# A change to a kernel

A Trainium2 kernel in raw Bass. Each change is traced through the code before it is run; then its result is given, and at the end why.

## The inputs

From the reference program:

~~~python
D_MODEL = 1024
BATCH = 1
SEQ = 512
DEPTH = 2
DEC_BATCH = 8
DEC_SEQ = 4
PAST_LEN = 2048
PAGE_SIZE = 128
HEAD_DIM = 64
D_A = D_MODEL // 2
D_B = D_MODEL // 2
N_HEADS_B = D_B // HEAD_DIM
CONV_A = 3
D_C = D_MODEL
CONV_C = 31
D_FF = ((8 * D_MODEL // 3 + 127) // 128) * 128
CONV_FFN = 3
Q_BLOCK = 128
N_EVEN = (DEPTH + 1) // 2
N_ODD = DEPTH // 2
EPS = 1e-6
D_IN0 = 3 * D_A + 3 * D_B + N_HEADS_B
kernel_name = 'hybrid_shortconv_fox_conformer_convffn_step'
_drawn_inputs = setup_inputs
def setup_inputs(seed: int = 0) -> dict:
    key = jax.random.key(seed)
    ks = jax.random.split(key, 32)
    n_pages = PAST_LEN // PAGE_SIZE
    n_used = DEC_BATCH * n_pages
    n_pool = n_used + n_used // 4
    def nrm(k, shape, scale):
        return jax.random.normal(k, shape, jnp.float32) * scale
    return {
        'x_prompt': nrm(ks[0], (BATCH, SEQ, D_MODEL), 1.0),
        'x_sample': nrm(ks[1], (DEC_BATCH, DEC_SEQ, D_MODEL), 1.0),
        'cache_k': nrm(ks[2], (N_EVEN, n_pool, PAGE_SIZE, N_HEADS_B, HEAD_DIM), 1.0),
        'cache_v': nrm(ks[3], (N_EVEN, n_pool, PAGE_SIZE, N_HEADS_B, HEAD_DIM), 1.0),
        'cache_logf': jax.nn.log_sigmoid(3.0 + nrm(ks[4], (N_EVEN, n_pool, PAGE_SIZE, N_HEADS_B), 1.0)),
        'page_table': jax.random.permutation(ks[5], n_pool)[:n_used].reshape(DEC_BATCH, n_pages).astype(jnp.int32),
        'state_conv_a': nrm(ks[6], (N_EVEN, DEC_BATCH, CONV_A - 1, D_A), 1.0),
        'state_conv_c': nrm(ks[7], (N_ODD, DEC_BATCH, CONV_C - 1, D_C), 1.0),
        'state_ffn': nrm(ks[8], (DEPTH, DEC_BATCH, CONV_FFN - 1, D_FF), 1.0),
        'norm_mix0': 1.0 + nrm(ks[9], (N_EVEN, D_MODEL), 0.02),
        'w_in0': nrm(ks[10], (N_EVEN, D_MODEL, D_IN0), D_MODEL ** -0.5),
        'b_forget': 3.0 + nrm(ks[11], (N_EVEN, N_HEADS_B), 0.1),
        'conv_a_w': nrm(ks[12], (N_EVEN, CONV_A, D_A), CONV_A ** -0.5),
        'q_norm': 1.0 + nrm(ks[13], (N_EVEN, HEAD_DIM), 0.02),
        'k_norm': 1.0 + nrm(ks[14], (N_EVEN, HEAD_DIM), 0.02),
        'w_out0': nrm(ks[15], (N_EVEN, D_A + D_B, D_MODEL), (D_A + D_B) ** -0.5),
        'norm_mix1': 1.0 + nrm(ks[16], (N_ODD, D_MODEL), 0.02),
        'w_pw1': nrm(ks[17], (N_ODD, D_MODEL, 2 * D_C), D_MODEL ** -0.5),
        'b_pw1': nrm(ks[18], (N_ODD, 2 * D_C), 0.02),
        'conv_c_w': nrm(ks[19], (N_ODD, CONV_C, D_C), CONV_C ** -0.5),
        'conv_c_b': nrm(ks[20], (N_ODD, D_C), 0.02),
        'ln_c_g': 1.0 + nrm(ks[21], (N_ODD, D_C), 0.02),
        'ln_c_b': nrm(ks[22], (N_ODD, D_C), 0.02),
        'w_pw2': nrm(ks[23], (N_ODD, D_C, D_MODEL), D_C ** -0.5),
        'norm_ffn': 1.0 + nrm(ks[24], (DEPTH, D_MODEL), 0.02),
        'w_up': nrm(ks[25], (DEPTH, D_MODEL, 2 * D_FF), D_MODEL ** -0.5),
        'conv_ffn_w': nrm(ks[26], (DEPTH, CONV_FFN, D_FF), CONV_FFN ** -0.5),
        'w_down': nrm(ks[27], (DEPTH, D_FF, D_MODEL), D_FF ** -0.5),
    }
def setup_inputs(seed=0):
    import zlib
    import numpy as np
    out = dict(_drawn_inputs(seed))
    spreads = {}
    factors = {'q_norm': 8.0,
     'k_norm': 2.933,
     'b_pw1': 2.722,
     'conv_c_b': 3.29,
     'ln_c_g': 5.359,
     'ln_c_b': 6.418}
    for name, (base, spread) in spreads.items():
        noise = np.random.default_rng([zlib.crc32(name.encode()), seed]).standard_normal(out[name].shape)
        drawn = base * np.exp(spread * noise) if base else spread * noise
        out[name] = __import__('jax').numpy.asarray(drawn.astype(out[name].dtype))
    for name, factor in factors.items():
        out[name] = (out[name] * factor).astype(out[name].dtype)
    return out
~~~

## The kernel

This version passes the check below. Parts that the changes do not touch are left out, as marked.

~~~python
from contextlib import ExitStack, contextmanager
import concourse.bass as bass
from concourse import mybir
F32 = mybir.dt.float32
F32R = mybir.dt.float32r
I32 = mybir.dt.int32
ALU = mybir.AluOpType
ACT = mybir.ActivationFunctionType
AX = mybir.AxisListType
ds = bass.ds
P = 128
D = 1024
DC = D // P
TP = 512
NB, NT = 8, 4
TS = NB * NT
T = TP + TS
HT = T // 2
NH, HD = 8, 64
PG = 16
# ... lines 21 to 23 left out
HALF = (12, 10)
CA, CF, CC = 3, 3, 31
# ... lines 26 to 28 left out
KS = 8
# ... lines 30 to 32 left out
FT = 2 + 2 * NB
# ... lines 34 to 36 left out
    def tick(self):
        self.local += 1
        return self.now()
    def now(self):
        at = self.base + self.local
        return at if self.i is None else self.i * self.per + at
    @contextmanager
    def loop(self, eng, start, end, per):
        self.base += self.local - start * per
        self.local = 0
        with eng.Fori(start, end) as i:
            self.i, self.per = i, per
            yield i
        assert self.local == per, (self.local, per)
        self.base += end * per
        self.local, self.i, self.per = 0, None, 0
# ... lines 53 to 55 left out
        self.turns, self.tiles, self.per_group = turns, tiles, per_group
# ... lines 57 to 67 left out
    rows = [("qkv", 3, DC, 1), ("gates", 3, DC, 1), ("out", 2, DC, 1)]
# ... lines 69 to 71 left out
    for name, turns, tiles, per in rows:
# ... lines 73 to 77 left out
    at, rows = 0, {}
# ... lines 79 to 81 left out
        rows[name] = (at, n)
# ... lines 83 to 91 left out
def build(nc, a, o):
    ph = plan()
    order = list(ph.values())
    prow, n_rows = param_rows()
    with ExitStack() as ctx:
        sem = lambda name: ctx.enter_context(nc.semaphore(name))
        top = [SCRATCH]
        def place(name, shape, dt, at=None):
            size = 4
            for n in shape[1:]:
                size *= n
            if at is None:
                at = top[0]
                top[0] += (size + 31) // 32 * 32
            assert at + size <= 229344, name
            return nc.alloc_sbuf_tensor_at(name, shape, dt, offset=at), at
        CH = T * 4
        x, _ = place("x", [P, DC, T], F32)
        xa_h, xa_at = place("xa_h", [P, DC, T], F32R)
        xa_l, _ = place("xa_l", [P, DC, T], F32R)
        h_h, hh_at = place("h_h", [P, HALF[0], T], F32R)
# ... lines 113 to 116 left out
        ident, _ = place("ident", [P, P], F32)
        ones, _ = place("ones", [P, P], F32)
        head_ones, _ = place("head_ones", [P, P], F32)
        causal, _ = place("causal", [P, P], F32)
        later, _ = place("later", [P, P], F32)
        params, _ = place("params", [P, n_rows], F32)
        r_all, _ = place("r_all", [P, T], F32)
        ssum, ss_at = place("ssum", [P, T], F32)
        sq, sq_at = place("sq", [P, 2, T], F32)
        tmp, tmp_at = place("tmp", [P, 2, T], F32)
        base = top[0]
        x_rows, _ = place("x_rows", [P, 5, D], F32, hh_at)
        p_rows, _ = place("p_rows", [P, 4, P], F32, hh_at + 5 * D * 4)
        qkv, _ = place("qkv", [P, 12, T], F32)
# ... lines 131 to 137 stand in the diff
        nbias, _ = place("nbias", [TS, NB, NH, NT], F32)
        small, _ = place("small", [P, 224], F32)
        fw, _ = place("fw", [P, DC, NH], F32)
        fw_h, _ = place("fw_h", [P, DC, NH], F32R)
        fw_l, _ = place("fw_l", [P, DC, NH], F32R)
        ext_a, _ = place("ext_a", [P, 4, NB, CA - 1 + NT], F32)
        tail_a, _ = place("tail_a", [P, 4, FT], F32)
        lf_row, _ = place("lf_row", [P, 5, NH], F32)
        m1, gmax, diag = small[:, 0:32], small[0:32, 32:33], small[0:32, 64:96]
        p_sum, rec = small[:, 96:128], small[:, 128:160]
# ... lines 148 to 150 left out
        rmax, rsum, rinv = small[:, 204:208], small[:, 208:212], small[:, 212:216]
        k_pg, _ = place("k_pg", [P, KS, 4 * P], F32, xa_at)
        cb, _ = place("cb", [P, NH, TP], F32, xa_at + KS * 2048)
        v_pg, _ = place("v_pg", [P, PG, 4 * P], F32, wh_at)
        u4, _ = place("u4", [P, 4, T], F32, hh_at + 8 * CH)
        g4, _ = place("g4", [P, 4, T], F32, hl_at + 8 * CH)
        lf_pg, _ = place("lf_pg", [P, D], F32, kt_at)
        lf_k, _ = place("lf_k", [P, NH * NB, PG], F32, kt_at + 4096)
        suf, _ = place("suf", [P, NH * NB, PG], F32, vt_at)
        pgix, _ = place("pgix", [P, 1], I32, vt_at + 4096)
        fz, _ = place("fz", [NH, T], F32, kt_at)
        fe, _ = place("fe", [NH, T], F32, kt_at + CH)
        seg, _ = place("seg", [NH, T], F32, kt_at + 2 * CH)
        cmask, _ = place("cmask", [NH, 2, TP], F32, kt_at)
        logf, _ = place("logf", [NH, T], F32, vt_at)
        cum, _ = place("cum", [NH, T], F32, vt_at + CH)
# ... lines 167 to 173 stand in the diff
        q_s, _ = place("q_s", [P, TP], F32, ss_at + 4096)
        k_s, _ = place("k_s", [P, TP], F32, ss_at + 6144)
        v_s, _ = place("v_s", [P, 4, P], F32, ss_at + 8192)
        top[0] = base
        gate, _ = place("gate", [P, 2, T], F32)
        cv, _ = place("cv", [P, 2, T], F32)
        sl, _ = place("sl", [P, 2, T], F32)
        sr, sr_at = place("sr", [P, 2, T], F32)
        ext_f, _ = place("ext_f", [P, FC, NB, CF - 1 + NT], F32)
        tail_f, _ = place("tail_f", [P, FC, FT], F32)
        f_row, fr_at = place("f_row", [FT, DFF], F32)
        yc, yc_at = place("yc", [P, DC, T], F32)
        y_row, _ = place("y_row", [P, 2, D], F32, yc_at)
        ua, _ = place("ua", [P, 2, T], F32, base)
        u, _ = place("u", [P, 2, T], F32, base + 2 * CH)
        sg, _ = place("sg", [P, 2, T], F32, base + 4 * CH)
        prod, _ = place("prod", [P, TS, CC], F32, sr_at)
        ext_c, _ = place("ext_c", [P, DC, NB, CC - 1 + NT], F32, hh_at + 8 * CH)
        c_row, _ = place("c_row", [4 * (CC - 1), 2, D], F32, hl_at + 8 * CH)
        tail_c, _ = place("tail_c", [P, DC, UT], F32, fr_at)
        u_row, _ = place("u_row", [UT, D], F32, fr_at + 4096)
        pair = [nc.alloc_psum_tensor(f"pair{n}", [P, 2, 512], F32) for n in range(2)]
        psum_s = nc.alloc_psum_tensor("psum_s", [P, 2, 512], F32)
        bank = [nc.alloc_psum_tensor(f"bank{n}", [P, 512], F32) for n in range(2)]
        pb = [pair[0][:, 0, :], pair[0][:, 1, :], pair[1][:, 0, :], pair[1][:, 1, :]]
# ... lines 199 to 210 left out
        s_dve = sem("dve_step")
        s_ya, s_cv, s_sl, s_sr, s_hhi, s_hlo = (sem(n) for n in (
            "y_a", "conv", "silu", "silu_r", "h_high", "h_low"))
        s_out, s_rowdma, s_aout = sem("written"), sem("row_written"), sem("a_written")
        s_misc, s_miscd = sem("short"), sem("short_read")
        s_suf, s_fz, s_fe, s_cum, s_cm, s_cbp, s_cb = (sem(n) for n in (
            "later_pages", "forget_in", "forget_ln", "cum", "c_masked", "c_spread", "c_copied"))
        s_qsq, s_hv, s_hrt, s_qk, s_tail = (sem(n) for n in ("qk_squares", "qk_var", "qk_root", "qk_normed", "tail"))
        s_k = [sem(f"k{n}") for n in range(KS)]
        s_v = [sem(f"v{n}") for n in range(PG)]
        s_tr, s_kt, s_sp, s_sc, s_sev = (sem(n) for n in (
            "page_turned", "page_copied", "page_scored", "batch_scored", "scores_read"))
# ... lines 223 to 228 stand in the diff
        s_rows, s_rowsd = sem("rows_turned"), sem("rows_read")
        s_fst, s_fstd = sem("state_turned"), sem("state_read")
        s_sig, s_u, s_ux, s_mu, s_xc, s_ty, s_s32 = (sem(n) for n in (
            "u_sig", "u", "u_kept", "mean", "centred", "scaled", "swish"))
# ... lines 233 to 235 left out
        par = lambda name, k: params[:, ds(k + prow[name][0], 1)]
        R = {}
# ... lines 238 to 252 left out
        def turns(eng, phase, body, peel=0):
# ... lines 254 to 268 left out
        def _(sp):
# ... lines 270 to 316 left out
            sp.wait_ge(s_slab, ph["gates"].slab1)
            def page_ids(b):
                return nc.values_load_multi_w_load_instructions(a["page_table"][ds(b, 1), :],
                                                                engines=(mybir.EngineType.SP,), min_val=0,
                                                                max_val=NPOOL - 1)[1]
            def page(b, p, pid, cache, slots, done, first):
                place_, arrived = ((k_pg, s_k) if cache == "cache_k" else (v_pg, s_v))
                if not first:
# ... lines 325 to 335 stand in the diff
                sp.wait_ge(s_rowsd, R["kv"] + 2 * t + 2)
                out(o["p_v"][0, 0, t * P:(t + 1) * P].rearrange("t h d -> t (h d)"), v_tok[:, t, :])
            sp.wait_ge(s_rowsd, R["kv"] + 10)
            out(o["s_k"][0].rearrange("b t h d -> (b t) (h d)"), s_row[:, 0, :])
            out(o["s_v"][0].rearrange("b t h d -> (b t) (h d)"), s_row[:, 1, :])
            sp.wait_ge(s_miscd, 9)
            with nc.allow_non_contiguous_dma(reason="32-byte rows of log forgets"):
                out(o["p_logf"][0, 0].rearrange("(t p) h -> p t h", p=P), lf_row[:, 0:4, :])
                out(o["s_logf"][0].rearrange("b t h -> (b t) h"), lf_row[0:TS, 4, :])
# ... lines 345 to 357 stand in the diff
                up, down = a["w_up"][l], a["w_down"][l]
                sp.wait_ge(s_xhi, 8 * NORM["out" if l == 0 else "pw2"] + 1)
                sp.wait_ge(s_out, 16 * n_out[0])
                sp.dma_start(f_row[0:2 * NB, :], a["state_ffn"][l].rearrange("b t d -> (b t) d")).then_inc(s_st, 16)
# ... lines 362 to 476 left out
        def _(act):
# ... lines 478 to 531 left out
            for h in range(NH):
                act.wait_ge(s_cbp, h + 1)
                A(cb[:, h, :], bank[(h + 1) % 2][:, :], ACT.Copy).then_inc(s_cb, 1)
            for t in range(5):
                for kv in range(2):
                    n = P if t < 4 else TS
                    act.wait_ge(s_rows, R["kv"] + 2 * t + kv + 1)
                    if t == 4:
                        dst = s_row[:, kv, :]
                    elif kv:
                        dst = v_tok[:, t, :]
                    else:
                        if t >= 2:
# ... lines 545 to 594 stand in the diff
                    act.wait_ge(s_oev, NB)
                A(h_h[:, 4 + c, :], qkv[:, c, :], ACT.Copy).then_inc(s_hhi, 1)
            act.wait_ge(s_pvp, NB * PG)
            for slot in range(3):
# ... lines 599 to 672 left out
        def _(dve):
# ... lines 674 to 676 left out
            def after():
                dve.wait_ge(s_dve, st.now())
# ... lines 679 to 771 left out
            for c in range(4):
# ... lines 773 to 781 left out
                for tap in range(CA - 1, -1, -1):
                    k = CA - 1 - tap
                    w = params[:, prow["conv_a"][0] + tap * 4 + c:prow["conv_a"][0] + tap * 4 + c + 1]
                    yp, ys = g4[:, c, k:TP], g4[:, c, TP:T].rearrange("p (b t) -> p b t", t=NT)
# ... lines 786 to 819 left out
            V.tensor_copy(a_out[:, :], bank[0][0:FT, :]).then_inc(s_miscd, 1)
            for h in range(NH):
                if h >= 2:
                    dve.wait_ge(s_cbp, h - 1)
                V.tensor_scalar(cmask[:, h % 2, :], cum[:, 0:TP], ident[0:NH, h:h + 1], None, ALU.mult).then_inc(s_cm, 1)
            dve.wait_ge(s_qk, 8)
            for c in range(4):
# ... lines 827 to 835 stand in the diff
            st.tick()
# ... lines 837 to 879 stand in the diff
                V.tensor_tensor(sc[:, 0:PG, :].rearrange("p g (h q) -> p (g h) q", q=NT),
                                psum_s[:, 0, :].rearrange("p (g q) -> p g q", q=NT),
# ... lines 882 to 888 stand in the diff
                V.tensor_tensor(sc[:, :, :].rearrange("p g (h q) -> p g h q", q=NT),
                                sc[:, :, :].rearrange("p g (h q) -> p g h q", q=NT),
                                cn_all[:, :, ds(b, 1), :].rearrange("p h b t -> p (h b) t").unsqueeze(1)
                                .to_broadcast([P, PG + 1, NH, NT]), ALU.add).then_inc(s_dve, 1)
# ... lines 893 to 914 stand in the diff
                                    bank[0][rows, 0:32].rearrange("p (c x) -> p c x", c=4)[:, :, NT * hh:NT * hh + NT],
                                    rec[rows, :].rearrange("p (c x) -> p c x", c=4)[:, :, NT * hh:NT * hh + NT],
                                    ALU.mult).then_inc(s_oev if hh else s_dve, 1)
# ... lines 918 to 929 stand in the diff
                dve.wait_ge(s_hhi, 5 + c)
                V.tensor_tensor(h_l[:, 4 + c, :], qkv[:, c, :], h_h[:, 4 + c, :].bitcast(F32), ALU.subtract)\
                 .then_inc(s_hlo, 1)
            def residual(phase, stage):
# ... lines 934 to 946 left out
            def ffn(l):
# ... lines 948 to 952 left out
                for half in range(2):
                    pu, pd = ph[f"up{l}{half}"], ph[f"down{l}{half}"]
                    with st.loop(dve, 0, pu.turns, 2 * 6) as i:
                        for b in range(2):
# ... lines 957 to 967 left out
                            for tap in range(CF - 1, -1, -1):
                                n = CF - 1 - tap
                                w = par("conv_f", kc + (l * CF * FC + tap * FC))
                                yp = cv[:, b, n:TP]
# ... lines 972 to 993 left out
                            V.tensor_tensor(flat(h_l[:, ds(i * 2 + b, 1), :]), tmp[:, b, :],
                                            flat(h_h[:, ds(i * 2 + b, 1), :]).bitcast(F32), ALU.subtract).then_inc(s_hlo, 1)
# ... lines 996 to 1000 left out
            for q in range(4):
                dve.wait_ge(s_fst, 2 + q)
                V.tensor_copy(ext_c[:, 2 * q:2 * q + 2, :, 0:CC - 1],
                              bank[q % 2][:, 0:480].rearrange("p (c b t) -> p c b t", c=2, b=NB)).then_inc(s_fstd, 1)
            inv_rms(SQ["down01"], SUM["down01"])
# ... lines 1006 to 1012 stand in the diff
                    scaled(ua[:, b, :], ph["pw1"].slab(i, 2 * b), 0)
                    dve.wait_ge(s_slab, ph["pw1"].slab(i, 2 * b + 1) + 1)
                    V.tensor_tensor(halves(sg[:, b, :]), gview(1), halves(r_all[:, :]), ALU.mult).then_inc(s_free, 1)
                    dve.wait_ge(s_sig, c + 1)
# ... lines 1017 to 1019 left out
                    V.tensor_copy(flat(tail_c[:, ds(c, 1), :]), u[:, b, T - UT:T]).then_inc(s_ux, 1)
                    V.tensor_copy(ue(CC - 1, CC - 1 + NT), u[:, b, TP:T].rearrange("p (b t) -> p b t", t=NT))\
                     .then_inc(s_dve, 1)
                    st.tick()
                    after()
                    for t in range(NT):
                        V.tensor_tensor(prod[:, :, :].rearrange("p (b t) k -> p b t k", t=NT)[:, :, t, :],
                                        ue(t, t + CC), taps[:, ds(c, 1), :].to_broadcast([P, NB, CC]), ALU.mult)\
                         .then_inc(s_dve, 1)
                        st.tick()
                    after()
                    V.tensor_reduce(flat(yc[:, ds(c, 1), TP:T]), prod[:, :, :], AX.X, ALU.add).then_inc(s_dve, 1)
                    st.tick()
                    after()
                    V.tensor_scalar(flat(yc[:, ds(c, 1), TP:T]), flat(yc[:, ds(c, 1), TP:T]), par("conv_cb", c), None,
                                    ALU.add).then_inc(s_dve, 1)
                    st.tick()
# ... lines 1037 to 1049 stand in the diff
            V.tensor_scalar(halves(r_all[:, :]), psum_s[:, :, 0:HT], 1.0 / D, None, ALU.mult).then_inc(s_mu, 1)
            dve.wait_ge(s_mu, 1)
            clear_sum(SUM["var"])
            def add_squares(m):
                dve.wait_ge(s_sq, 8 * SQ["var"] + m + 1)
                dve.wait_ge(s_ss, 9 * SUM["var"] + m + 1)
                V.tensor_tensor(ssum[:, :], ssum[:, :], sq[:, m % 2, :], ALU.add).then_inc(s_ss, 1)
            for m in range(DC):
                V.tensor_tensor(yc[:, m, :], yc[:, m, :], r_all[:, :], ALU.subtract).then_inc(s_xc, 1)
# ... lines 1059 to 1073 left out
        def _(pe):
            mm, tr = nc.tensor.matmul, nc.tensor.transpose
            xa = lambda t: (xa_h[:, t, :], xa_l[:, t, :])
            hid = lambda t: (h_h[:, t, :], h_l[:, t, :])
            def slab(phase, i, j, moving, ready=None):
                first, last = j % phase.per_group == 0, j % phase.per_group == phase.per_group - 1
# ... lines 1080 to 1157 left out
            for i in range(3):
                for j in range(4):
                    slab(p, i, j, xa)
                    c = 4 * i + j
                    if c < 8:
# ... lines 1163 to 1167 left out
                        for half in range(2):
                            ins = mm(psum_s[:, half, 0:HT], head_ones[:, :], sq[:, c % 2, half * HT:(half + 1) * HT],
# ... lines 1170 to 1185 left out
            for c in range(4):
                ins = tr(bank[0][0:FT, c * P:(c + 1) * P], tail_a[:, c, :], ident[:, :])
            ins.then_inc(s_misc, 1)
            for h in range(NH):
# ... lines 1190 to 1193 left out
                mm(bank[(h + 1) % 2][:, :], ones[0:NH, :], cmask[:, h % 2, :], start=True, stop=True).then_inc(s_cbp, 1)
            pe.wait_ge(s_qk, 8)
            pe.wait_ge(s_cb, NH)
            for t in range(5):
                for kv in range(2):
                    n = P if t < 4 else TS
                    if t:
                        pe.wait_ge(s_rowsd, 2 * t + kv - 1)
                    for c in range(4):
                        ins = tr(bank[kv][0:n, c * P:(c + 1) * P], qkv[:, 4 + 4 * kv + c, t * P:t * P + n], ident[:, :])
# ... lines 1204 to 1248 stand in the diff
                for c in range(4):
                    ins = mm(psum_s[:, 0, p * 32 + c * 8:p * 32 + c * 8 + 8], kt[:, p % 4, c * P:(c + 1) * P],
                             q_diag[:, c, ds(b, 1), :].rearrange("p a x -> p (a x)"), start=True, stop=True)
                ins.then_inc(s_sp, 1)
            def max_turn(b):
                pe.wait_ge(s_m1, b + 1)
                tr(bank[1][0:32, 0:P], m1, ident[:, :]).then_inc(s_mt, 1)
# ... lines 1256 to 1301 stand in the diff
                    if k not in seen:
                        seen.add(k)
                        ready(k)
                for j in range(4):
# ... lines 1306 to 1319 left out
            def rows_out(group, src, parts, n, busy):
                if busy:
                    pe.wait_ge(s_rowsd, group - 1)
                for c in range(n):
                    ins = tr(bank[group % 2][0:parts, c * P:(c + 1) * P], src(c), ident[:, :])
                ins.then_inc(s_rows, 1)
            def ffn(l):
                pe.wait_ge(s_st, 16 * (2 if l == 0 else 5))
                for c in range(FC):
                    ins = tr(bank[0][:, c * 2 * NB:(c + 1) * 2 * NB], f_row[0:2 * NB, c * P:(c + 1) * P],
# ... lines 1330 to 1394 left out
~~~

## The check

Each version is built for the chip and then run in the instruction-level simulator with its race detector on. The run must end, and the outputs must be finite and agree with the reference within bounds. A version can fail by a data race, a semaphore race, a deadlock, NaN or inf, wrong values, a read of memory that it has not written, or a refusal by the build. The simulator fills memory that was never written with NaN and refuses most reads of bytes that still belong to an earlier tile. The race detector takes semaphore waits and drains, with what follows from them, as order. Queue order serves between TensorE's matmuls and transposes, except in the row-tile case below; on another engine it does not order a compute instruction's write after an earlier compute instruction's read, whatever the distance. It also counts as data races, when nothing orders them, two engines on one PSUM bank and 32-partition quadrant, reads included; two matmuls from different row tiles of one tiling mode into one bank and quadrant; and two Pool instructions in which different Q7 cores both read or both write the same 16 partitions, the cores being counted from each operand's start partition. A wait on an engine's compute instruction covers its earlier compute instructions. Most reads of SBUF or PSUM bytes last written under another tensor's name are refused, padding included.

## Change 1, to the kernel above

~~~diff
--- before.py
+++ after.py
@@ -131,7 +131,7 @@
         kt, kt_at = place("kt", [P, 4, 4 * P], F32)
         v_tok, vt_at = place("v_tok", [P, 4, 4 * P], F32)
         sc, sc_at = place("sc", [P, PG + 1, 32], F32)
-        pr, pr_at = place("pr", [P, PG + 1, 32], F32)
+        pr, _ = place("pr", [P, 2, PG + 1, 32], F32, hh_at + 4 * CH)
         dk, _ = place("dk", [P, NB, PG, NH], F32)
         cn_all, _ = place("cn_all", [P, NH, NB, NT], F32)
         q_diag, _ = place("q_diag", [P, 4, NB, 8], F32)
@@ -167,7 +167,7 @@
         cnm, _ = place("cnm", [NH, NH, TS], F32, vt_at + 2 * CH)
         k_row, _ = place("k_row", [P, 2, 4 * P], F32, hh_at + 8 * CH)
         s_row, _ = place("s_row", [TS, 2, 4 * P], F32, hh_at + 8 * CH + 4096)
-        a_row, _ = place("a_row", [2 * NB, 4 * P], F32, pr_at)
+        a_row, _ = place("a_row", [2 * NB, 4 * P], F32, sc_at)
         a_out, _ = place("a_out", [FT, 4 * P], F32, sc_at)
         sb, _ = place("sb", [P, 4, TP], F32, hl_at + 8 * CH)
         pt, _ = place("pt", [P, 2, TP], F32, ss_at)
@@ -223,6 +223,7 @@
         s_m1, s_mt, s_dg, s_mb = (sem(n) for n in ("max_keys", "max_turned", "max_diag", "max_spread"))
         s_sm, s_p, s_lp, s_l = (sem(n) for n in ("shifted", "exps", "exps_added", "exps_summed"))
         s_pvp, s_oev, s_rec = sem("page_valued"), sem("values_read"), sem("inv_sum")
+        s_qd = sem("q_side_by_side")
         s_qs, s_s, s_sb, s_pe = (sem(n) for n in ("pair_copied", "p_scored", "p_biased", "p_exp"))
         s_sbr, s_pn, s_ptt, s_ptc, s_po, s_pod = (sem(n) for n in (
             "p_read", "p_norm", "p_turned", "p_tcopied", "p_valued", "p_out"))
@@ -325,11 +326,9 @@
                     sp.wait_ge(done, b * PG + (p - slots + 1))
                 sp.dma_start(place_[:, p % slots, :], a[cache][0, ds(pid, 1)].rearrange("a k h d -> (a k) (h d)"))\
                   .then_inc(arrived[p % slots], 16)
-            pids = page_ids(0)
+            first_ids = page_ids(0)
             for p in range(KS):
-                page(0, p, pids[p], "cache_k", KS, s_tr, True)
-            for p in range(PG):
-                page(0, p, pids[p], "cache_v", PG, s_pvp, True)
+                page(0, p, first_ids[p], "cache_k", KS, s_tr, True)
             for t in range(4):
                 sp.wait_ge(s_rowsd, R["kv"] + 2 * t + 1)
                 out(o["p_k"][0, 0, t * P:(t + 1) * P].rearrange("t h d -> t (h d)"), k_row[:, t % 2, :], s_rowdma)
@@ -345,13 +344,22 @@
             out(o["p_conv_a"][0, 0], a_out[0:2, :], s_aout)
             out(o["s_conv_a"][0].rearrange("b t d -> (b t) d"), a_out[2:FT, :], s_aout)
             for p in range(KS, PG):
-                page(0, p, pids[p], "cache_k", KS, s_tr, False)
-            with sp.Fori(1, NB) as b:
-                pids = page_ids(b)
+                page(0, p, first_ids[p], "cache_k", KS, s_tr, False)
+            for p in range(PG):
+                page(0, p, first_ids[p], "cache_v", PG, s_pvp, True)
+            def batch_pages(b, with_values=True):
+                keys = page_ids(b)
+                values = page_ids(b - 1) if with_values else None
                 for p in range(PG):
-                    page(b, p, pids[p], "cache_k", KS, s_tr, False)
-                for p in range(PG):
-                    page(b, p, pids[p], "cache_v", PG, s_pvp, False)
+                    page(b, p, keys[p], "cache_k", KS, s_tr, False)
+                    if with_values:
+                        page(b - 1, p, values[p], "cache_v", PG, s_pvp, False)
+            batch_pages(1, False)
+            with sp.Fori(2, NB) as b:
+                batch_pages(b)
+            last_ids = page_ids(NB - 1)
+            for p in range(PG):
+                page(NB - 1, p, last_ids[p], "cache_v", PG, s_pvp, False)
             for j in range(4):
                 load(ph["out"], 1, j, cols(w_out, 512 + j * P))
             def ffn(l):
@@ -545,50 +553,47 @@
                             act.wait_ge(s_rowdma, 16 * t)
                         dst = k_row[:, t % 2, :]
                     A(dst, bank[kv][0:n, :], ACT.Copy).then_inc(s_rowsd, 1)
-            def pair_turn(i):
-                if not isinstance(i, int):
-                    act.wait_ge(s_po, i * 8)
-                act.wait_ge(s_qk, 8)
-                one = lambda ap: ap.rearrange("p a t -> p (a t)")
-                A(q_s[:, :], one(qkv[:, ds(i, 1), 0:TP]), ACT.Copy, scale=HD ** -0.5).then_inc(s_qs, 1)
-                A(k_s[:, :], one(qkv[:, ds(i + 4, 1), 0:TP]), ACT.Copy).then_inc(s_qs, 1)
-                act.wait_ge(s_rowsd, R["kv"] + 10)
-                A(v_s[:, :, :], v_tok[:, :, ds(i * P, P)], ACT.Copy).then_inc(s_qs, 1)
-                def exps(w):
-                    n = (w % 4 + 1) * P
-                    act.wait_ge(s_sb, i * 8 + (w + 1))
-                    A(sb[:, w % 4, 0:n], sb[:, w % 4, 0:n], ACT.Exp, bias=rmax[:, w % 4:w % 4 + 1],
-                      accum_out=rsum[:, w % 4:w % 4 + 1]).then_inc(s_pe, 1)
-                exps(0)
-                for w in range(8):
-                    if w < 7:
-                        exps(w + 1)
-                    n = (w % 4 + 1) * P
-                    act.wait_ge(s_ptt, i * 8 + (w + 1))
-                    if not (isinstance(i, int) and w < 2):
-                        act.wait_ge(s_po, i * 8 + (w - 1))
-                    A(pt[:, w % 2, 0:n], bank[w % 2][:, 0:n], ACT.Copy).then_inc(s_ptc, 1)
-            pair_turn(0)
-            with act.Fori(1, 4) as i:
-                pair_turn(i)
-            def batch_turn(b, first, scores=True):
+            act.wait_ge(s_qk, 8)
+            act.wait_ge(s_rowsd, R["kv"] + 10)
+            one = lambda ap: ap.rearrange("p a t -> p (a t)")
+            def batch_exps(b, par):
+                act.wait_ge(s_sm, b + 1)
+                A(pr[:, par, :, :], sc[:, :, :], ACT.Exp).then_inc(s_p, 1)
+            def batch(i, bb):
+                b = i * 2 + bb
+                def turned_p(w):
+                    n = (w + 1) * P
+                    act.wait_ge(s_ptt, b * 4 + (w + 1))
+                    if not (isinstance(b, int) and b * 4 + w < 2):
+                        act.wait_ge(s_po, b * 4 + (w - 1))
+                    A(pt[:, w % 2, 0:n], pb[3][:, 0:n], ACT.Copy).then_inc(s_ptc, 1)
                 for p in range(PG):
-                    if not (first and p < 4):
+                    if p % 4 == 0 and p:
+                        turned_p(p // 4 - 1)
+                    if not (isinstance(b, int) and b * PG + p < 4):
                         act.wait_ge(s_sp, b * PG + (p - 3))
                     act.wait_ge(s_tr, b * PG + (p + 1))
-                    A(kt[:, p % 4, :], pb[p % 4], ACT.Copy).then_inc(s_kt, 1)
-                    if p == 11 and not first:
-                        exps_of(b)
-            def exps_of(b):
-                act.wait_ge(s_sm, b)
-                if not (isinstance(b, int) and b < 2):
-                    act.wait_ge(s_pvp, (b - 1) * PG)
-                A(pr[:, :, :], sc[:, :, :], ACT.Exp).then_inc(s_p, 1)
-            batch_turn(0, True)
-            batch_turn(1, False)
-            with act.Fori(2, NB) as b:
-                batch_turn(b, False)
-            exps_of(NB)
+                    A(kt[:, p % 4, :], pb[p % 2], ACT.Copy).then_inc(s_kt, 1)
+                    if bb == 0 and p == 0:
+                        A(q_s[:, :], one(qkv[:, ds(i, 1), 0:TP]), ACT.Copy, scale=HD ** -0.5).then_inc(s_qs, 1)
+                        A(k_s[:, :], one(qkv[:, ds(i + 4, 1), 0:TP]), ACT.Copy).then_inc(s_qs, 1)
+                    if bb == 0 and p == 1:
+                        A(v_s[:, :, :], v_tok[:, :, ds(i * P, P)], ACT.Copy).then_inc(s_qs, 1)
+                    if p % 4 == 2:
+                        w = p // 4
+                        n = (w + 1) * P
+                        act.wait_ge(s_sb, b * 4 + (w + 1))
+                        A(sb[:, w, 0:n], sb[:, w, 0:n], ACT.Exp, bias=rmax[:, w:w + 1],
+                          accum_out=rsum[:, w:w + 1]).then_inc(s_pe, 1)
+                    if p == 6 and not (isinstance(b, int) and b == 0):
+                        batch_exps(b - 1, 1 - bb)
+                turned_p(3)
+            batch(0, 0)
+            batch(0, 1)
+            with act.Fori(1, NB // 2) as i:
+                batch(i, 0)
+                batch(i, 1)
+            batch_exps(NB - 1, 1)
             act.wait_ge(s_pod, 4)
             for c in range(4):
                 if c == 0:
@@ -827,9 +832,7 @@
                 for hh in range(2):
                     V.tensor_scalar(q_diag[HD * hh:HD * hh + HD, c, :, NT * hh:NT * hh + NT],
                                     qkv[HD * hh:HD * hh + HD, c, TP:T].rearrange("p (b t) -> p b t", t=NT),
-                                    HD ** -0.5, None, ALU.mult).then_inc(s_dve, 1)
-                    st.tick()
-            after()
+                                    HD ** -0.5, None, ALU.mult).then_inc(s_qd, 1)
             V.tensor_tensor(nbias[:, :, :, :], nbias[:, :, :, :],
                             cns.unsqueeze(1).unsqueeze(3).to_broadcast([TS, NB, NH, NT]), ALU.subtract)\
              .then_inc(s_dve, 1)
@@ -837,43 +840,24 @@
             after()
             def attended(i):
                 dve.wait_ge(s_po, i * 8 + 8)
-                V.tensor_scalar(flat(qkv[:, ds(i, 1), 0:TP]), psum_s[:, 0, :], 1.0, None, ALU.mult).then_inc(s_pod, 1)
-            def pair_turn(i):
-                def bias(w):
-                    hh, qb = w // 4, w % 4
-                    n = (qb + 1) * P
-                    dve.wait_ge(s_s, i * 8 + (w + 1))
-                    if w == 0:
-                        dve.wait_ge(s_cb, NH)
-                    if not (isinstance(i, int) and w < 4):
-                        dve.wait_ge(s_ptt, i * 8 + (w - 3))
-                    V.scalar_tensor_tensor(sb[:, w % 4, 0:n], pb[w % 4][:, 0:n], small[:, ds(i * 2 + (160 + qb * NH + hh), 1)],
-                                           flat(cb[:, ds(i * 2 + hh, 1), 0:n]), ALU.add, ALU.subtract).then_inc(s_sbr, 1)
-                    dve.wait_ge(s_sbr, i * 8 + (w + 1))
-                    V.tensor_tensor(sb[:, w % 4, n - P:n], sb[:, w % 4, n - P:n], causal[:, :], ALU.add).then_inc(s_dve, 1)
-                    st.tick()
-                    after()
-                    V.tensor_reduce(rmax[:, w % 4:w % 4 + 1], sb[:, w % 4, 0:n], AX.X, ALU.max, negate=True)\
-                     .then_inc(s_sb, 1)
-                def norm(w):
-                    n = (w % 4 + 1) * P
-                    dve.wait_ge(s_pe, i * 8 + (w + 1))
-                    V.reciprocal(rinv[:, w % 4:w % 4 + 1], rsum[:, w % 4:w % 4 + 1]).then_inc(s_dve, 1)
-                    st.tick()
-                    after()
-                    V.tensor_scalar(sb[:, w % 4, 0:n], sb[:, w % 4, 0:n], rinv[:, w % 4:w % 4 + 1], None, ALU.mult)\
-                     .then_inc(s_pn, 1)
-                for w in range(9):
-                    if w < 8:
-                        bias(w)
-                    if w == 1 and not isinstance(i, int):
-                        attended(i - 1)
-                    if w >= 1:
-                        norm(w - 1)
-            pair_turn(0)
-            with st.loop(dve, 1, 4, 16) as i:
-                pair_turn(i)
-            attended(3)
+                V.tensor_scalar(flat(qkv[:, ds(i, 1), 0:TP]), psum_s[:, 1, :], 1.0, None, ALU.mult).then_inc(s_pod, 1)
+            def bias(b, w):
+                n = (w + 1) * P
+                dve.wait_ge(s_s, b * 4 + (w + 1))
+                V.scalar_tensor_tensor(sb[:, w, 0:n], pb[2][:, 0:n], small[:, ds(b + (160 + w * NH), 1)],
+                                       flat(cb[:, ds(b, 1), 0:n]), ALU.add, ALU.subtract).then_inc(s_sbr, 1)
+                dve.wait_ge(s_sbr, b * 4 + (w + 1))
+                V.tensor_tensor(sb[:, w, n - P:n], sb[:, w, n - P:n], causal[:, :], ALU.add).then_inc(s_dve, 1)
+                st.tick()
+                after()
+                V.tensor_reduce(rmax[:, w:w + 1], sb[:, w, 0:n], AX.X, ALU.max, negate=True).then_inc(s_sb, 1)
+            def norm(b, w):
+                n = (w + 1) * P
+                dve.wait_ge(s_pe, b * 4 + (w + 1))
+                V.reciprocal(rinv[:, w:w + 1], rsum[:, w:w + 1]).then_inc(s_dve, 1)
+                st.tick()
+                after()
+                V.tensor_scalar(sb[:, w, 0:n], sb[:, w, 0:n], rinv[:, w:w + 1], None, ALU.mult).then_inc(s_pn, 1)
             wide = lambda ap, n: ap.unsqueeze(1).to_broadcast([P, n, 32])
             def logits(b):
                 dve.wait_ge(s_sc, b + 1)
@@ -882,7 +866,7 @@
                                 dk[:, ds(b, 1), :, :].rearrange("p b g h -> p (b g h)").unsqueeze(2)
                                 .to_broadcast([P, PG * NH, NT]), ALU.add).then_inc(s_dve, 1)
                 st.tick()
-                V.tensor_tensor(sc[0:TS, PG, :], psum_s[0:TS, 1, 0:32],
+                V.tensor_tensor(sc[0:TS, PG, :], bank[1][0:TS, 256:288],
                                 nbias[:, ds(b, 1), :, :].rearrange("p b h q -> p (b h q)"), ALU.add).then_inc(s_sev, 1)
                 dve.wait_ge(s_sev, b + 1)
                 after()
@@ -893,22 +877,25 @@
                 st.tick()
                 after()
                 V.tensor_reduce(m1, sc[:, :, :].rearrange("p g x -> p x g"), AX.X, ALU.max).then_inc(s_m1, 1)
-            def shift(b):
+            def biggest(b):
                 dve.wait_ge(s_mt, b + 1)
                 V.tensor_reduce(gmax, bank[1][0:32, 0:P], AX.X, ALU.max).then_inc(s_dve, 1)
                 st.tick()
                 after()
                 V.tensor_scalar(diag, ident[0:32, 0:32], gmax, None, ALU.mult).then_inc(s_dg, 1)
+            def shift(b):
                 dve.wait_ge(s_mb, b + 1)
                 V.tensor_tensor(sc[:, :, :], sc[:, :, :], wide(bank[1][:, P:P + 32], PG + 1), ALU.subtract)\
                  .then_inc(s_sm, 1)
+            def total(b, par):
                 dve.wait_ge(s_p, b + 1)
-                V.tensor_reduce(p_sum, pr[:, :, :].rearrange("p g x -> p x g"), AX.X, ALU.add).then_inc(s_lp, 1)
+                V.tensor_reduce(p_sum, pr[:, par, :, :].rearrange("p g x -> p x g"), AX.X, ALU.add).then_inc(s_lp, 1)
+            def inverse(b):
                 dve.wait_ge(s_l, b + 1)
                 V.reciprocal(rec, bank[1][:, 192:224]).then_inc(s_rec, 1)
-                dve.wait_ge(s_rec, b + 1)
             def values(b):
                 dve.wait_ge(s_pvp, b * PG + PG)
+                dve.wait_ge(s_rec, b + 1)
                 for hh in range(2):
                     rows = slice(HD * hh, HD * hh + HD)
                     V.tensor_tensor(qkv[rows, 0:4, ds(b * NT + TP, NT)],
@@ -918,12 +905,40 @@
                     if not hh:
                         st.tick()
             dve.wait_ge(s_aout, 32)
-            logits(0)
-            with st.loop(dve, 0, NB - 1, 4) as b0:
-                shift(b0)
-                logits(b0 + 1)
-                values(b0)
+            def batch(i, bb):
+                b = i * 2 + bb
+                known = isinstance(b, int)
+                if bb == 0 and not known:
+                    attended(i - 1)
+                bias(b, 0)
+                if not (known and b == 0):
+                    biggest(b - 1)
+                norm(b, 0)
+                if not (known and b == 0):
+                    shift(b - 1)
+                bias(b, 1)
+                norm(b, 1)
+                if not (known and b == 0):
+                    total(b - 1, 1 - bb)
+                if not known:
+                    values(b - 2)
+                if not (known and b == 0):
+                    inverse(b - 1)
+                for w in (2, 3):
+                    bias(b, w)
+                    norm(b, w)
+                logits(b)
+            batch(0, 0)
+            batch(0, 1)
+            with st.loop(dve, 1, NB // 2, 24) as i:
+                batch(i, 0)
+                batch(i, 1)
+            attended(3)
+            biggest(NB - 1)
             shift(NB - 1)
+            total(NB - 1, 1)
+            values(NB - 2)
+            inverse(NB - 1)
             values(NB - 1)
             after()
             for c in range(4):
@@ -1006,7 +1021,7 @@
             clear_sum(SUM["mean"])
             dve.wait_ge(s_out, 16 * n_out[1])
             taps = params[:, prow["conv_c"][0]:prow["conv_c"][0] + CC * DC].rearrange("p (k c) -> p c k", c=DC)
-            with st.loop(dve, 0, ph["pw1"].turns, 2 * (CC + 7)) as i:
+            with st.loop(dve, 0, ph["pw1"].turns, 2 * (CC + 8)) as i:
                 for b in range(2):
                     c = i * 2 + b
                     ue = lambda lo, hi: ext_c[:, ds(c, 1), :, lo:hi].rearrange("p a b t -> p (a b) t")
@@ -1037,13 +1052,20 @@
                     for tap in range(CC - 1, -1, -1):
                         n = CC - 1 - tap
                         w = par("conv_c", c + tap * DC)
-                        yp = flat(yc[:, ds(c, 1), n:TP])
+                        yp = tmp[:, b, n:TP] if n % 2 else flat(yc[:, ds(c, 1), n:TP])
                         if n == 0:
                             V.tensor_scalar(yp, u[:, b, 0:TP], w, par("conv_cb", c), ALU.mult, ALU.add).then_inc(s_dve, 1)
+                        elif n == 1:
+                            V.tensor_scalar(yp, u[:, b, 0:TP - n], w, None, ALU.mult).then_inc(s_dve, 1)
                         else:
+                            dve.wait_ge(s_dve, st.now() - 1)
                             V.scalar_tensor_tensor(yp, u[:, b, 0:TP - n], w, yp, ALU.mult, ALU.add).then_inc(s_dve, 1)
                         st.tick()
-                        after()
+                    after()
+                    V.tensor_tensor(flat(yc[:, ds(c, 1), 1:TP]), flat(yc[:, ds(c, 1), 1:TP]), tmp[:, b, 1:TP], ALU.add)\
+                     .then_inc(s_dve, 1)
+                    st.tick()
+                    after()
                     dve.wait_ge(s_ss, c + (9 * SUM["mean"] + 1))
                     V.tensor_tensor(ssum[:, :], ssum[:, :], flat(yc[:, ds(c, 1), :]), ALU.add).then_inc(s_ss, 1)
             dve.wait_ge(s_stat, SUM["mean"] + 1)
@@ -1204,45 +1226,27 @@
                     ins.then_inc(s_rows, 1)
             pe.wait_ge(s_rowsd, R["kv"] + 10)
             pe.wait_ge(s_free, ph["gates"].group1)
-            def pair_turn(i):
-                def score(w):
-                    hh, qb = w // 4, w % 4
-                    n = (qb + 1) * P
-                    rows = slice(HD * hh, HD * hh + HD)
-                    if not (isinstance(i, int) and w < 4):
-                        pe.wait_ge(s_sbr, i * 8 + (w - 3))
-                    mm(pb[w % 4][:, 0:n], q_s[rows, qb * P:(qb + 1) * P], k_s[rows, 0:n], start=True, stop=True)\
-                        .then_inc(s_s, 1)
-                pe.wait_ge(s_qs, i * 3 + 3)
-                score(0)
-                score(1)
-                for w in range(8):
-                    if w < 6:
-                        score(w + 2)
-                    hh, qb = w // 4, w % 4
-                    pe.wait_ge(s_pn, i * 8 + (w + 1))
-                    if not (isinstance(i, int) and w < 2):
-                        pe.wait_ge(s_ptc, i * 8 + (w - 1))
-                    for kb in range(qb + 1):
-                        ins = tr(bank[w % 2][:, kb * P:(kb + 1) * P], sb[:, w % 4, kb * P:(kb + 1) * P], ident[:, :])
-                    ins.then_inc(s_ptt, 1)
-                    pe.wait_ge(s_ptc, i * 8 + (w + 1))
-                    if w == 0 and not isinstance(i, int):
-                        pe.wait_ge(s_pod, i)
-                    for kb in range(qb + 1):
-                        ins = mm(psum_s[HD * hh:HD * hh + HD, 0, qb * P:(qb + 1) * P], v_s[:, kb, HD * hh:HD * hh + HD],
-                                 pt[:, w % 2, kb * P:(kb + 1) * P], start=kb == 0, stop=kb == qb)
-                    ins.then_inc(s_po, 1)
-            pair_turn(0)
-            with pe.Fori(1, 4) as i:
-                pair_turn(i)
-            pe.wait_ge(s_pod, 4)
-            def turn_page(b, p, first):
+            def p_score(b, bb, w):
+                n = (w + 1) * P
+                rows = slice(HD * bb, HD * bb + HD)
+                mm(pb[2][:, 0:n], q_s[rows, w * P:(w + 1) * P], k_s[rows, 0:n], start=True, stop=True).then_inc(s_s, 1)
+            def p_turn(b, w):
+                pe.wait_ge(s_pn, b * 4 + (w + 1))
+                for kb in range(w + 1):
+                    ins = tr(pb[3][:, kb * P:(kb + 1) * P], sb[:, w, kb * P:(kb + 1) * P], ident[:, :])
+                ins.then_inc(s_ptt, 1)
+            def p_value(b, bb, w):
+                pe.wait_ge(s_ptc, b * 4 + (w + 1))
+                rows = slice(HD * bb, HD * bb + HD)
+                for kb in range(w + 1):
+                    ins = mm(psum_s[rows, 1, w * P:(w + 1) * P], v_s[:, kb, rows], pt[:, w % 2, kb * P:(kb + 1) * P],
+                             start=kb == 0, stop=kb == w)
+                ins.then_inc(s_po, 1)
+            pe.wait_ge(s_qd, 8)
+            def turn_page(b, p):
                 pe.wait_ge(s_k[p % KS], b * 32 + 16 * (p // KS + 1))
-                if not (first and p < 4):
-                    pe.wait_ge(s_kt, b * PG + (p - 3))
                 for c in range(4):
-                    ins = tr(pb[p % 4][:, c * P:(c + 1) * P], k_pg[:, p % KS, c * P:(c + 1) * P], ident[:, :])
+                    ins = tr(pb[p % 2][:, c * P:(c + 1) * P], k_pg[:, p % KS, c * P:(c + 1) * P], ident[:, :])
                 ins.then_inc(s_tr, 1)
             def score_page(b, p):
                 pe.wait_ge(s_kt, b * PG + (p + 1))
@@ -1256,46 +1260,76 @@
             def max_spread(b):
                 pe.wait_ge(s_dg, b + 1)
                 mm(bank[1][:, P:P + 32], ones[0:32, :], diag, start=True, stop=True).then_inc(s_mb, 1)
-            def value(b):
+            def exp_sums(b):
                 pe.wait_ge(s_lp, b + 1)
                 mm(bank[1][:, 192:224], ones[:, :], p_sum, start=True, stop=True).then_inc(s_l, 1)
+            def value_new(b, par):
                 if not (isinstance(b, int) and b == 0):
                     pe.wait_ge(s_oev, b)
                 for c in range(4):
-                    mm(bank[0][:, c * 8:c * 8 + 8], s_row[:, 1, c * P:(c + 1) * P], pr[0:TS, PG, c * 8:c * 8 + 8],
+                    mm(bank[0][:, c * 8:c * 8 + 8], s_row[:, 1, c * P:(c + 1) * P], pr[0:TS, par, PG, c * 8:c * 8 + 8],
                        start=c == 0, stop=False, skip_group_check=True)
+            def value_page(b, par, p):
+                pe.wait_ge(s_v[p], b * 16 + 16)
+                for c in range(4):
+                    ins = mm(bank[0][:, c * 8:c * 8 + 8], v_pg[:, p, c * P:(c + 1) * P], pr[:, par, p, c * 8:c * 8 + 8],
+                             start=False, stop=p == PG - 1, skip_group_check=True)
+                ins.then_inc(s_pvp, 1)
+            def batch(i, bb):
+                b = i * 2 + bb
+                known = isinstance(b, int)
+                before = not (known and b == 0)
                 for p in range(PG):
-                    pe.wait_ge(s_v[p], b * 16 + 16)
-                    for c in range(4):
-                        ins = mm(bank[0][:, c * 8:c * 8 + 8], v_pg[:, p, c * P:(c + 1) * P], pr[:, p, c * 8:c * 8 + 8],
-                                 start=False, stop=p == PG - 1, skip_group_check=True)
-                    ins.then_inc(s_pvp, 1)
-            def scores(b, first):
-                for p in range(PG + 2):
-                    if p < PG:
-                        turn_page(b, p, first)
-                    if p == 2 and not first:
+                    if before and p == 2:
+                        max_turn(b - 1)
+                    if before and p == 4:
+                        max_spread(b - 1)
+                    if before and p == 8:
+                        exp_sums(b - 1)
+                    turn_page(b, p)
+                    if p < 8 and not known:
+                        value_page(b - 2, bb, p + 8)
+                    if p >= 8 and before:
+                        if p == 8:
+                            value_new(b - 1, 1 - bb)
+                        value_page(b - 1, 1 - bb, p - 8)
+                    if p == 1 and before:
                         pe.wait_ge(s_sev, b)
-                    if p >= 2:
-                        score_page(b, p - 2)
-                    if not first:
-                        if p == 4:
-                            max_turn(b - 1)
-                        if p == 8:
-                            max_spread(b - 1)
+                    if p:
+                        score_page(b, p - 1)
+                    if p % 4 == 0 and p:
+                        if p == 4 and bb == 0:
+                            pe.wait_ge(s_qs, i * 3 + 3)
+                            if not known:
+                                pe.wait_ge(s_pod, i)
+                        p_value(b, bb, p // 4 - 1)
+                    if p % 4 == 1:
+                        if p == 1 and bb == 0:
+                            pe.wait_ge(s_qs, i * 3 + 2)
+                        p_score(b, bb, p // 4)
+                    if p % 4 == 3:
+                        p_turn(b, p // 4)
+                score_page(b, PG - 1)
                 for c in range(4):
-                    ins = mm(psum_s[0:TS, 1, c * 8:c * 8 + 8], qkv[:, 4 + c, TP:T],
+                    ins = mm(bank[1][0:TS, 256 + c * 8:256 + c * 8 + 8], qkv[:, 4 + c, TP:T],
                              q_diag[:, c, ds(b, 1), :].rearrange("p a x -> p (a x)"), start=True, stop=True)
                 ins.then_inc(s_sc, 1)
-            scores(0, True)
-            scores(1, False)
-            value(0)
-            with pe.Fori(2, NB) as b:
-                scores(b, False)
-                value(b - 1)
+                p_value(b, bb, 3)
+            batch(0, 0)
+            batch(0, 1)
+            with pe.Fori(1, NB // 2) as i:
+                batch(i, 0)
+                batch(i, 1)
             max_turn(NB - 1)
+            for p in range(4):
+                value_page(NB - 2, 0, 8 + p)
             max_spread(NB - 1)
-            value(NB - 1)
+            for p in range(4, 8):
+                value_page(NB - 2, 0, 8 + p)
+            exp_sums(NB - 1)
+            value_new(NB - 1, 1)
+            for p in range(PG):
+                value_page(NB - 1, 1, p)
             def gemm(phase, moving, ready, between=None):
                 seen = set()
                 def once(k):
~~~

### Trace

1. The diff, in order.
 - `pr` becomes `[P, 2, 17, 32]`, at `hh_at + 4 * CH`.
 - `a_row` moves to `sc_at`, and semaphore `s_qd` is added.
 - SP: value pages are loaded one batch behind key pages, on `s_tr`, `s_pvp`, `s_k`, `s_v`.
 - ACT: prompt and decode work merge in `batch`. It uses `pb[0..1]` for pages, `pb[3]` for turned probabilities, and `pr[:, par]`.
 - DVE: the q_diag writes count on `s_qd`. `attended` reads `psum_s[:, 1]`, and the new-token scores move to `bank[1][0:TS, 256:288]`. `shift` is split into `biggest`, `shift`, `total` and `inverse`, interleaved with `bias` and `norm`. The loop has 24 ticks.
 - DVE convolution: two chains, in `yc` and `tmp`, with a merge.
 - PE: `batch` interleaves pages, pair scores and values over `pb`, `psum_s` and both banks.

2. `pr` bytes: 2·17·32·4 = 4352 = 2·CH (CH = 2176), so it covers exactly `h_h[:, 4:6]`. The later ACT write of `h_h[:, 4 + c]` comes after `act.wait_ge(s_oev, NB)`. `values(NB-1)` waits for every `s_pvp`, and DVE's last read in `total` is earlier on DVE. Each half is fully written by Exp before it is read, so this closes.

3. `a_row` takes 2048 bytes, floats 0 to 511 of `sc`. The padding group `PG` begins at float 512 and is untouched. `a_out` already shared those bytes. The a_row load and transpose are left out, and nothing printed contradicts their preceding `a_out`.

4. SP, middle trip b=2: key page p waits for `s_tr` 32+p-7, and value page (1,p) waits for `s_pvp` p+1. PE finishes value pages 0 to 7 of batch 0 during batch 1, and pages 8 to 15 during batch 2 at p=0 to 7. Value (1,8) needs only PE at p=0 of batch 2, while key (2,9) is needed at p=9. No cycle follows. The register budget for two page-id lists is not shown.

5. Are page banks safe without the `s_kt` wait in `turn_page`? `turn_page(p)` rewrites the bank of page p-2. The preceding trip ran `score_page(p-2)`, which waited for `s_kt` p-1, the copy of that page. At p=0 and p=1, the previous batch's pages 14 and 15 were scored before its end. `kt` slots are held by `s_sp` p-3. Closed.

6. Pair scores all use `pb[2]`, with row tile 0 for bb=0 and 64 for bb=1. Before `p_score(b, w)`, PE passed `p_turn` of the preceding turn, which waits for `s_pn`. That `norm` follows the `bias` that read `pb[2]`, and `bias` itself waited for `s_s`. Thus both the bank access and the row-tile change are ordered. The lost DVE wait on `s_ptt` is replaced: `s_s` of a later PE instruction covers the earlier transpose read of `sb[:, w]`. PE's wait for `s_cb`, passed earlier, carries through `s_s` too.

7. `pb[3]`: `p_value` waits for `s_ptc` before the next `p_turn`. The `pt` slots wait for `s_po` at b·4+w-1, which names the use two turns back. `psum_s[:, 1]` is overwritten only after `s_pod` ≥ i, and `psum_s[:, 0]` after `s_sev` ≥ b. Both close.

8. `bank[1]` for b=2: `max_turn(1)` waits for `s_m1`=2, after logits(1) read columns 256:288. `s_dg` guards the spread and `s_lp` guards the sums. New-token scores follow `p_turn(2,3)`, whose `s_pn`=12 follows DVE `inverse(1)`. No bank conflict appears.

9. `bank[0]`: `value_new(b-1)` starts the bank at p=8, after `s_oev` b-1. Pages then accumulate through p=7 of the next batch with no other write there. `pr` half b-1 last held b-3. PE finished that half in batch b-1, before the `s_tr` of batch b that ACT waits for. This closes.

10. Could a cycle arise? For b=2: `s_s` at p=1 allows `bias(2,0)`, `s_mt` at p=2 allows `biggest(1)`, and ACT's exp at p=2 allows `norm(2,0)`. `p_turn` passes at p=3 and `max_spread` at p=4, then `shift(1)` runs. ACT at p=6 runs both exps, so `norm(2,1)` and `total(1)` complete. PE at p=8 then passes `exp_sums(1)`; `values(0)` has its sixteen pages by p=7, and `s_oev`=1 frees `value_new(1)`. No cycle appears.

11. Ticks per batch: bias 4, norm 4, biggest 1, logits 2, values 1, giving 12, or 24 for two. In the convolution, 31 taps plus the merge add one, matching `CC + 8`. A tap waits for `st.now() - 1`, which covers the tap two before, its chain's producer. `after()` precedes the merge. These close.

12. The same-engine reuse of `rec` remains. Is `inverse(b-1)`'s write ordered after `values(b-2)`'s read? At b=2 DVE issues `total(1)`, `values(0)`, `inverse(1)`. `values(0)` waits for `s_pvp`=16 and `s_rec`=1, then two tensor_tensor instructions read `rec[rows, :]`, incrementing `s_dve` and `s_oev`. `inverse(1)` then runs `dve.wait_ge(s_l, b + 1)`, here 2, and `V.reciprocal(rec, ...)`.

13. Does `s_l`=2 imply those reads completed? It comes from PE `exp_sums(1)`, which waited for `s_lp`=2, the `total(1)` instruction. That is before `values(0)` in DVE order. PE waits for `s_oev`=1 only in `value_new(1)`, issued after `exp_sums(1)`, so `s_l` does not carry it. No DVE wait on `s_dve`, `s_oev` or another later DVE result stands between the reads and the write.

14. Does DVE queue order serve? The check says that outside TensorE it does not order a compute instruction's write after an earlier compute instruction's read. The Trainium skill's vector-engine page describes a pipeline drain between operations, but calls it a start-to-start gap and not a visibility fence. The old loop had `biggest`'s `after()` between `values` and the next reciprocal; that wait on a later DVE instruction covered the reads. The new order puts `biggest` before `values`, losing it.

15. The pair recurs in every batch from b=2, and in the tail (`values(NB - 2)`, `inverse(NB - 1)`). Other DVE rewrites have their cover: `p_sum` and `diag` through PE replies, `rinv` through `after()`.

16. Ranking: the unordered write of `rec` after its reads is certain on every schedule, first at batch 2. The hidden register budget is only a possibility. Banks, counts and waits otherwise close. The forecast is a data race on SBUF `rec`.

Verdict before the run: it fails with a data race (chance of passing: 8 in 100).

### Result

The version failed with a data race.

~~~text
RaceCondition: Single-core race (core 0)
WRITE(small_78) without proper synchronization with prior op READ(small_78) which is DVE instruction #245, but this WRITE is only synchronized with DVE instructions through #244.
Prior Instruction I-4840 : DVE TensorTensor out=[dt.float32@qkv_69_set:R[DVE_tmp_4847][[6528, 64], [544, 4], [1, 4]]] in=[dt.float32@bank0_set:[[512, 64], [8, 4], [1, 4]], dt.float32@small_78_set+128:[[224, 64], [8, 4], [1, 4]]] op=AluOpType.mult  update:S[dve_step]++1
[cut]
~~~

## Trying a fix

Steps 12 to 14 found it. `small_78` at offset 128 is `rec`; instruction #245 is the `hh` = 0 multiply of `values(b-2)`, its `dve_step` update the sign, and the reciprocal in `inverse(b-1)` is covered only through #244. Only `s_oev` also covers the `hh` = 1 read.

~~~diff
--- before.py
+++ after.py
@@ -892,4 +892,6 @@
                 V.tensor_reduce(p_sum, pr[:, par, :, :].rearrange("p g x -> p x g"), AX.X, ALU.add).then_inc(s_lp, 1)
             def inverse(b):
+                if not (isinstance(b, int) and b == 0):
+                    dve.wait_ge(s_oev, b)
                 dve.wait_ge(s_l, b + 1)
                 V.reciprocal(rec, bank[1][:, 192:224]).then_inc(s_rec, 1)
~~~

When `inverse(b)` runs, `values(b-1)` has been issued, so `s_oev` reaches b without any later work and the wait cannot deadlock; it covers both reads of `rec`, in the loop and in the tail. `inverse(0)` has no earlier read. No tick is added, so 24 stays right. The remaining risk is a second fault behind the first, in the interleaved phases, the convolution's two chains or the left-out lines. Chance of passing: 77 in 100.

The patched version passed the check.

The pass confirms that `dve.wait_ge(s_oev, b)` cures the race, in the loop and in the tail, in the simulator; the patched version was not run on a chip. "Only `s_oev` also covers the `hh` = 1 read" holds of the two increments in `values`. By the code, `inverse` placed after `bias(b, 2)` would be covered by the `after()` there, and the tail would need its own wait; that was not run.

## Why change 1 failed

The deciding rule is the check's: queue order on an engine other than TensorE does not order a compute instruction's write after an earlier compute instruction's read, whatever the distance.

In the passing kernel the `after()` in `shift`, on the `gmax` reduction issued after the previous `values`, covered those reads before the reciprocal.

Whether a chip would be harmed was not tried: the failure shown is the race detector's.

The trace in hindsight. Steps 12 to 14 decided it, and the message bears out the arithmetic of step 13: order through one DVE instruction, with the next one missed.

Step 14 misnames a place: "The old loop had `biggest`'s `after()`". The old kernel has no `biggest`; those lines stood in `shift`, and the change split them off. The protection it describes is right.

Recounted and standing: 4352 bytes for `pr`, `s_pn` = 12, 12 ticks per batch and 24 per loop trip, one more tick in the convolution.

The pass of the patched version settles step 4's doubt about registers and the cycle doubt of step 10, for the simulator. Step 3 rested on left-out lines for the a_row load. No second fault showed.

To carry over. When steps are split or reordered on the queue of an engine other than TensorE, check for each reused buffer that a wait or an explicit drain between its last read and its next write covers that read; for a read on the queue's own engine, a reply from another engine covers only what that other engine had waited for.
